# A change to a kernel

A Trainium2 kernel in raw Bass. Each change is traced through the code before it is run; then its result is given, and at the end why.

## The inputs

From the reference program:

~~~python
D_MODEL = 2048
BATCH = 1
SEQ = 256
DEPTH = 1
RET_HEADS = 4
RET_HEAD_DIM = 256
RET_WIDTH = RET_HEADS * RET_HEAD_DIM
RET_CHUNK = 128
RET_ROPE_THETA = 10000.0
MOBA_HEADS = 8
MOBA_HEAD_DIM = 128
MOBA_WIDTH = MOBA_HEADS * MOBA_HEAD_DIM
MOBA_BLOCK = 256
MOBA_TOPK = 3
MOBA_Q_CHUNK = 64
ROPE_THETA = 500000.0
ROT_DIM = MOBA_HEAD_DIM // 4
D_FF = 5632
CONV_WIDTH = 3
EPS = 1e-6
IN_SIZES = (RET_WIDTH, RET_WIDTH, RET_WIDTH, RET_WIDTH,
            MOBA_WIDTH, MOBA_WIDTH, MOBA_WIDTH,
            D_MODEL, D_MODEL)
IN_TOTAL = sum(IN_SIZES)
BRANCH_WIDTH = 1024
N_BRANCH = 3
A_HEADS = 8
A_KV_HEADS = 2
A_HEAD_DIM = 128
A_WIDTH = A_HEADS * A_HEAD_DIM
IDX_HEADS = 16
IDX_DIM = 64
TOPK_MAX = 256
IDX_SCALE = (IDX_DIM ** -0.5) * (IDX_HEADS ** -0.5)
A_SCALE = A_HEAD_DIM ** -0.5
B_HEADS = 8
B_Q_RANK = 512
B_KV_RANK = 256
B_NOPE = 128
B_ROPE = 64
B_QK_DIM = B_NOPE + B_ROPE
B_V = 128
B_WIDTH = B_HEADS * B_V
B_SCALE = B_QK_DIM ** -0.5
ROPE_THETA_2 = 10000.0
def setup_inputs(seed=0):
    out = dict(first_inputs(seed))
    for name, value in second_inputs(seed + 1).items():
        if name != "x":
            out[name + "_2"] = value
    return out
def setup_inputs(seed=0):
    import zlib
    import numpy as np
    out = dict(_drawn_inputs(seed))
    spreads = {}
    factors = {'ret_norm_w': 3.061,
     'conv_b': 6.304,
     'norm_g_2': 5.932,
     'mem_norm_g_2': 8.0,
     'a_q_norm_g_2': 8.0,
     'a_k_norm_g_2': 8.0,
     'b_q_lat_norm_g_2': 8.0,
     'b_kv_lat_norm_g_2': 8.0,
     'b_q_norm_g_2': 8.0,
     'b_k_norm_g_2': 8.0,
     'c_q_norm_g_2': 8.0,
     'c_k_norm_g_2': 8.0}
    for name, (base, spread) in spreads.items():
        noise = np.random.default_rng([zlib.crc32(name.encode()), seed]).standard_normal(out[name].shape)
        drawn = base * np.exp(spread * noise) if base else spread * noise
        out[name] = __import__('jax').numpy.asarray(drawn.astype(out[name].dtype))
    for name, factor in factors.items():
        out[name] = (out[name] * factor).astype(out[name].dtype)
    return out
~~~

## The kernel

This version passes the check below. Parts that the changes do not touch are left out, as marked.

~~~python
from contextlib import ExitStack
import concourse.bass as bass
import numpy as np
from concourse import mybir
F32 = mybir.dt.float32
F32R = mybir.dt.float32r
I32 = mybir.dt.int32
ALU = mybir.AluOpType
ACT = mybir.ActivationFunctionType
AX_X = mybir.AxisListType.X
ds = bass.ds
P = 128
D = 2048
S = 256
T = S // P
FF = 5632
CH = 512
GK = 2
KT = D // P
RING = 4
# ... lines 21 to 25 left out
NCH = D // CH
GD = KT // GK
GW = W // P // GK
# ... lines 29 to 31 left out
CAUS = 3 * P
# ... lines 33 to 43 left out
GROUP0, PROD0 = {}, {}
_g = _n = 0
for _name, _groups, _prods in PHASES:
    GROUP0[_name], PROD0[_name] = _g, _n
    _g, _n = _g + _groups, _n + _prods
GROUPS = _g
MOBA0, RET0, C0, A0, B0, HEADS = 0, 8, 12, 16, 24, 28
PAR = {}
def _columns(table, *widths):
    at = 0
# ... lines 54 to 62 left out
def make_constants():
# ... lines 64 to 72 left out
    for h in range(4):
        lg = np.log1p(-np.exp2(-5.0 - h))
        own = np.where(tri, np.exp(lg * np.maximum(i[:, None] - i[None, :], 0)), 0)
# ... lines 76 to 95 left out
    put("lo", np.tile(low, 4)[:, None])
    put("hi", np.tile(high, 4)[:, None])
# ... lines 98 to 101 left out
class At:
    def __init__(self, base, i=0, per=0):
        self.base, self.i, self.per = base, i, per
    def count(self, k=0):
        return self.base + k + self.i * self.per if self.per else self.base + k
    def slot(self, k):
        return (self.base + k) % RING
    def turn(self, k):
        n = (self.base + k) // RING
        return n + self.i * (self.per // RING) if self.per else n
class Chain:
    def __init__(self, wait, sem):
        self.wait, self.sem, self.total, self.k, self.i, self.per = wait, sem, 0, 0, 0, 0
    def link(self, ins):
        self.k += 1
        ins.then_inc(self.sem, 1)
        self.wait(self.sem, self.total + self.k + self.i * self.per if self.per else self.total + self.k)
# ... lines 119 to 123 left out
    def leave(self, n):
        assert self.k == self.per, (self.k, self.per)
        self.total, self.k, self.i, self.per = self.total + n * self.per, 0, 0, 0
def build(nc, x_in, mem_in, w_stream, params, final_w, pos_pack, constants, out):
    with ExitStack() as ctx:
        def sem(name):
            return ctx.enter_context(nc.semaphore(name))
        START = DMA_SCRATCH + P
        cursor = [START]
        def take(nbytes):
            at = cursor[0]
            cursor[0] += nbytes
            return at
        def sb(name, shape, dt, at):
            return nc.alloc_sbuf_tensor_at(name, shape, dt, offset=at)
        KB = 1024
        at_x, at_ht, at_pa, at_pb, at_u2 = take(16 * KB), take(32 * KB), take(36 * KB), take(16 * KB), take(16 * KB)
        at_u0, at_u1 = take(16 * KB), take(16 * KB)
        X = sb("X", [P, T, D], F32, at_x)
        HT = sb("HT", [P, KT, 2, S], F32R, at_ht)
        PA = sb("PA", [P, T, 4096], F32, at_pa)
        PAC = sb("PAC", [P, 8, T, CH], F32, at_pa)
        PB = sb("PB", [P, T, D], F32, at_pb)
# ... lines 147 to 152 stand in the diff
        MERGED = {"merged1": sb("MERGED1", [P, T, D], F32, at_pb), "merged2": sb("MERGED2", [P, T, D], F32, at_pa + 20 * KB)}
        at_sgx = take(16 * KB)
        SGX = sb("SGX", [P, NCH * T * CH], F32, at_sgx)
        QB = sb("QB", [P, T, 1536], F32, at_pa)
        KVB = sb("KVB", [P, T, 2048], F32, at_u0)
        U = [sb("U0", [P, 8, 2, S], F32R, at_u0), sb("U1", [P, 8, 2, S], F32R, at_u1),
             sb("U2", [P, 8, 2, S], F32R, at_u2)]
        ACTT = sb("ACTT", [P, FT, 2, S], F32R, at_u0)
        FINALW = sb("FINALW", [P, D], F32, at_u0 + 8 * KB)
        FU = sb("FU", [P, FT, S + 2], F32, at_u1)
        FY = sb("FY", [P, FT, S], F32, at_u1 + 4160)
        FA = sb("FA", [P, FT, S], F32, at_pa + 16 * KB)
        FP = sb("FP", [P, FT, S], F32, at_pa + 20 * KB)
        DECAY = sb("DECAY", [P, 4, CAUS], F32, at_u2 + 8 * KB)
# ... lines 167 to 171 left out
        LATT = sb("LATT", [P, 6, 2, S], F32R, at_sgx + 4 * KB)
        SG = {"merge_moba": sb("SG_MOBA", [P, T, CH], F32, at_u2), "merge_c": sb("SG_C", [P, T, CH], F32, at_u2 + 12 * KB),
# ... lines 174 to 181 left out
        SC = sb("SC", [P, 512], F32, at_x + 8 * KB)
        PR = sb("PR", [P, 512], F32, at_x + 10 * KB)
        PT = sb("PT", [P, 512], F32, at_x + 12 * KB)
        OF = sb("OF", [P, T, 256], F32, at_x + 14 * KB)
# ... lines 186 to 202 left out
        RAW = sb("RAW", [P, RING, GK, CH], F32, take(16 * KB))
        WH = sb("WH", [P, RING, GK, CH], F32R, take(16 * KB))
        WL = sb("WL", [P, RING, GK, CH], F32R, take(16 * KB))
# ... lines 206 to 221 left out
        PS = ctx.enter_context(nc.psum_tensor("PS", [P, 8, 512], F32))
# ... lines 223 to 227 left out
        def par(name, k=0, n=1):
            o = k + PAR[name][0]
            return PARAM[:, ds(o, n)]
# ... lines 231 to 235 left out
        IK, IW, KV_LAT, KPE = slice(0, 64), 64, slice(80, 336), slice(336, 400)
        PB_KV, PB_Z, PB_KPE = slice(512, 768), 768, slice(768 + W, 768 + W + 64)
        def rows(dram):
            return dram.rearrange("(t p) d -> p t d", p=P)
        raw_landed = [sem(f"raw_landed{s}") for s in range(RING)]
        hi_split = sem("hi_split")
        lo_split = sem("lo_split")
        group_used = sem("group_used")
        prod_free = sem("prod_free")
# ... lines 245 to 248 left out
        ffn_silu = sem("ffn_silu")
        ffn_prod = sem("ffn_prod")
        ffn_hi = sem("ffn_hi")
        ffn_lo = sem("ffn_lo")
        x_first = [sem(f"x_first{c}") for c in range(NCH)]
# ... lines 254 to 259 stand in the diff
        mem_lo = sem("mem_lo")
        ident_made = sem("ident_made")
        norm_consts = sem("norm_consts")
        x_begun = sem("x_begun")
        half_split = sem("half_split")
        tables_loaded = sem("tables_loaded")
# ... lines 266 to 276 left out
        tr_lo = sem("tr_lo")
# ... lines 278 to 342 left out
        TR = {"h1": 0, "merged1": 16, "h2": 32, "h3": 48, "lat": 64, "merged2": 70}
        BIAS_AT = (3, 5, 8, 11, 13, 15)
        SPLIT_FIRST = (1, 1, 2, 3, 4, 6, 8, 11)
        def pairs_ahead(q):
            return [k for k in range(2 * q + 2 if q else 0, 2 * q + 4) if k < KT]
        PAIRS = 8
        TWOS = PAIRS // 2
        TOPK_AT = 4 * TWOS + 2
# ... lines 351 to 356 stand in the diff
        last_tiles = [12, 13, 14, 15]
        @block.sync
        def _(sp):
            stream = w_stream.rearrange("g p (k n) -> g p k n", k=GK)
            def load(g, g_index, slot):
                sp.dma_start(RAW[:, slot], stream[g_index].rearrange("g p k n -> (g p) k n")).then_inc(raw_landed[slot], 16)
            half = CH // 2
            sp.dma_start(X[:, :, 0:half], rows(x_in)[:, :, 0:half]).then_inc(x_begun, 16)
            sp.dma_start(X[:, :, half:CH], rows(x_in)[:, :, half:CH]).then_inc(x_first[0], 16)
            for g in range(1, RING):
                load(g, ds(g, 1), g)
# ... lines 368 to 377 stand in the diff
        @block.gpsimd
        def _(pool):
            def hold(sem, value):
                pool.wait_ge(sem, value)
                pool.sem_inc(pool_held, 1)
            ch = Chain(hold, pool_chain)
            link = ch.link
            def rstd(n, ready, done_sem, value, ms=MS):
                hold(ready, value)
                link(pool.tensor_tensor(ms[:, 0:n], ms[:, 0:n], con("eps")[:, 0:n], ALU.add))
                ins = pool.tensor_tensor(ms[:, 0:n], ms[:, 0:n], con("half")[:, 0:n], ALU.pow)
                if done_sem is None:
# ... lines 390 to 392 left out
            def rotate(x1, x2, cos, sin, t1, t2, last_sem):
# ... lines 394 to 397 left out
                link(pool.tensor_tensor(x1, x1, t1, ALU.subtract))
                pool.tensor_tensor(x2, x2, t2, ALU.add).then_inc(last_sem, 1)
# ... lines 400 to 450 left out
            hold(head_out, RET0 + 4 + 1)
            hold(pos_loaded, 32)
            with pool.Fori(0, NCH) as i:
                for seg in range(3):
                    hold(dist_used, At(seg + 1, i, 3).count())
                    q = POSB[:, ds(i * 8 + (32 if seg else 0), 8)].unsqueeze(2).broadcast_to([P, 8, P])
                    k = POSB[:, 64 + (P if seg == 2 else 0):64 + (P if seg == 2 else 0) + P].unsqueeze(1).broadcast_to([P, 8, P])
                    pool.tensor_tensor(DI[:], q, k, ALU.subtract).then_inc(dist_ready, 1)
            def low_splits(name, first, end):
                g = At(GROUP0[name])
                for j in range(first + RING, end + RING):
                    hold(hi_split, g.count(j + 1))
                    hold(lo_split, g.count(j))
                    s = g.slot(j)
                    pool.tensor_tensor(WL[:, s], RAW[:, s], WH[:, s].bitcast(F32), ALU.subtract).then_inc(lo_split, 1)
            low_splits("up_ret", GW, POOL_SPLITS)
            rstd(2, norm_ms, norm_rstd, 2, XR[:, 2:4])
            rstd(2, norm_ms, norm_rstd, 3)
# ... lines 469 to 474 stand in the diff
                ch.enter(h, 3)
                hold(qk_tr, At(C0, h, 1).count(1))
                link(pool.tensor_copy(QK[:, 0], PB[:, :, ds(h * 256, 256)]))
                pool.tensor_copy(QK[:, 1], CKV[:, :, ds(h * 256, 256)]).then_inc(qk_raw, 1)
                rstd(4, qk_ms, None, At(0, h, 1).count(1))
# ... lines 480 to 482 left out
            hold(prod_free, 2 + PROD0["b_proj"])
            hold(head_out, C0 + 4 + 1)
            link(pool.tensor_copy(QK[:, 1, :, 0:64], PAC[:, 7, :, IK]))
            pool.tensor_copy(QK[:, 1, :, 64:P], PAC[:, 7, :, IK]).then_inc(idx_fixed, 1)
            with pool.Fori(0, 2) as i:
                for p in range(2):
                    hold(idx_tr, At(1 + p, i, 2).count())
                    src = PAC[:, ds(i + 5, 1), :, 2 * p * P:2 * (p + 1) * P].rearrange("p a t d -> p (a t) d")
                    pool.tensor_copy(QK[:, 0], src).then_inc(idx_fixed, 1)
            def inverse_roots(ms):
                eps, half = [con(n)[:, 0:ms.shape[1] * ms.shape[2]].rearrange("p (t h) -> p t h", t=ms.shape[1])
                             for n in ("eps", "half")]
                link(pool.tensor_tensor(ms, ms, eps, ALU.add))
# ... lines 496 to 540 left out
        def _(pe):
            def group(g, j, body):
                pe.wait_ge(lo_split, g.count(j + 1))
                body(g.slot(j)).then_inc(group_used, 1)
            def rows_product(g, n, j, q, nq, left, cols=CH):
                pair = 2 * (n % 2)
                def body(slot):
                    for kk in range(GK):
                        k = q * GK + kk
                        for t in range(T):
                            hi, lo = left[:, k, 0, t * P:(t + 1) * P], left[:, k, 1, t * P:(t + 1) * P]
                            o = PS[:, pair + t, 0:cols]
                            pe.matmul(o, hi, WH[:, slot, kk, 0:cols], start=k == 0, stop=False)
                            pe.matmul(o, hi, WL[:, slot, kk, 0:cols], start=False, stop=False)
                            ins = pe.matmul(o, lo, WH[:, slot, kk, 0:cols], start=False, stop=k == nq * GK - 1)
                    return ins
                group(g, j, body)
            def product(g, n, j, nq, left, steps=None, before=None, cols=CH):
                pe.wait_ge(prod_free, n.count(1))
# ... lines 560 to 572 left out
            def product_loop(name, iters, parts, steps=None, first=0):
                with pe.Fori(first, iters) as i:
                    products(name, parts, i, steps)
# ... lines 576 to 578 left out
            def transposes(name, src, ks):
                for k in ks:
                    at = TR[name] + k
                    if at >= 4:
                        pe.wait_ge(tr_lo, at - 3)
# ... lines 584 to 586 left out
            def as_it_arrives(name, src):
                def before(q):
# ... lines 589 to 592 left out
                    pe.wait_ge(tr_lo, TR[name] + 2 * q + 2)
# ... lines 594 to 603 left out
            def head_scores(br, H):
                pe.wait_ge(qkt_ready, H.count(1))
                last = len(br["d"]) - 1
                if br is RET:
# ... lines 608 to 612 left out
                    pe.sem_inc(pt_done, 1)
# ... lines 614 to 666 left out
            def first_group():
# ... lines 668 to 685 left out
                ins.then_inc(group_used, 1)
# ... lines 687 to 696 left out
            def moba_step(i, p):
                for r in range(2):
                    H = At(MOBA0 + r, i, 2)
                    if p - 8 * r == 3:
                        pe.wait_ge(qk_tr, H.count(2))
                        pe.sem_inc(qkt_ready, 1)
# ... lines 703 to 708 left out
            def ret_step(i, p):
                H = At(RET0, i, 1)
                st = head_steps(RET, H, lambda s: PA[:, s, ds(i * 256 + 2 * W, 256)], (None, 6, None, 7, None))
                if p == 6:
                    pe.wait_ge(head_out, H.count(1))
                    pe.wait_ge(qk_tr, H.count(2))
                    pe.sem_inc(qkt_ready, 1)
# ... lines 716 to 731 left out
            def out_steps(name, chunks):
                def before(p):
                    if p < GD:
                        pe.wait_ge(tr_lo, TR[name] + 2 * p + 2)
# ... lines 736 to 741 left out
            pe.sem_inc(tr_done, FT * TURNED)
# ... lines 743 to 749 left out
            def ffn_up(g, u, j, before=None):
                bank = 0 if u.base % 2 else 2
                for q in range(GD):
                    if before:
                        before(q)
                    def body(slot):
                        for kk in range(GK):
                            k = q * GK + kk
                            for t in range(T):
                                hi, lo = HT[:, k, 0, t * P:(t + 1) * P], HT[:, k, 1, t * P:(t + 1) * P]
                                o = PS[:, bank + t, :]
                                pe.matmul(o, hi, WH[:, slot, kk, :], start=k == 0, stop=False)
                                pe.matmul(o, hi, WL[:, slot, kk, :], start=False, stop=False)
                                ins = pe.matmul(o, lo, WH[:, slot, kk, :], start=False, stop=k == KT - 1)
                        return ins
                    group(g, j + q, body)
            def ffn_down(g, j, blk, banks, free):
                for c in range(NCH):
                    free(c)
                    for q in range(2):
                        if c == 0:
                            pe.wait_ge(ffn_lo, blk.count(q + 1))
                        def body(slot):
                            for kk in range(GK):
                                k = q * GK + kk
                                for t in range(T):
                                    hi, lo = ACTT[:, k, 0, t * P:(t + 1) * P], ACTT[:, k, 1, t * P:(t + 1) * P]
                                    o = PS[:, banks[c] + t, :]
                                    pe.matmul(o, hi, WH[:, slot, kk, :], start=k == 0, stop=False)
                                    pe.matmul(o, hi, WL[:, slot, kk, :], start=False, stop=False)
                                    ins = pe.matmul(o, lo, WH[:, slot, kk, :], start=False, stop=k == FT - 1)
                            return ins
                        group(g, j + 2 * c + q, body)
            g0 = GROUP0["ffn"]
            def h2_rest(q):
                pe.wait_ge(tr_lo, TR["h2"] + 2 * q + 2)
                if q == GD - 1:
                    pe.sem_inc(tr_done, HALF)
            ffn_up(At(g0), At(0), 0, h2_rest)
            pe.wait_ge(prod_free, 2 + PROD0["mem1"])
# ... lines 790 to 817 left out
            def h3_steps(p):
                if p == 9:
                    pe.wait_ge(norm_rows, 4)
                transposes("h3", ROWS, h3_tiles(p))
            straight("mem2", 2, GD, MEMT, h3_steps)
            def h3_rest(p):
                if p < GD:
                    pe.wait_ge(tr_lo, TR["h3"] + 2 * p + 2)
# ... lines 826 to 832 stand in the diff
                st = head_steps(CMEM, H, lambda s: CKV[:, s, ds(i * 256 + W, 256)],
                                (None, 9, None, 13, None) if turned else (None, 9, 11, 12, 14))
                if p == 9:
                    pe.wait_ge(head_out, H.count(1))
                if p in st:
                    st[p]()
                if p == 9 and turned:
                    pe.sem_inc(pt_done, 1)
            product_loop("a_proj", 3, [(GD, HT)] * 2, c_step)
            for m, cols in ((0, CH), (1, LASTA)):
                product(At(GROUP0["a_proj"] + 6 * GD), At(PROD0["a_proj"] + 6 + m), m * GD, GD, HT,
                        lambda p: c_step(3, p), None, cols)
# ... lines 845 to 876 left out
            pe.wait_ge(tr_lo, TR["lat"] + 6)
# ... lines 878 to 895 left out
            def pair_scores(H):
                pe.wait_ge(qkt_ready, H.count(1))
                pe.wait_ge(head_out, H.count(1))
                cols = (slice(0, P), slice(P, CAUS))
# ... lines 900 to 948 left out
            pe.sem_inc(tr_done, FT * TURNED)
# ... lines 950 to 952 left out
            pe.wait_ge(prod_free, n.count(1))
            for q in range(GD - 1):
                rows_product(g, n.base, (NCH - 1) * GD + q, q, GD, HT)
            def last_body(slot):
                for t in range(T):
                    for kk in range(GK):
                        k = (GD - 1) * GK + kk
                        hi, lo = HT[:, k, 0, t * P:(t + 1) * P], HT[:, k, 1, t * P:(t + 1) * P]
# ... lines 961 to 969 left out
        def _(act):
            ch = Chain(act.wait_ge, act_chain)
            link = ch.link
            def split(g, j):
                act.wait_ge(raw_landed[g.slot(j)], g.turn(j) * 16 + 16)
# ... lines 975 to 981 left out
            def evacuations(name, g, i, p, per_iter, dst, func=ACT.Copy, inv=None):
                if p % GD == GD - 1:
                    c = p // GD
                    n = At(PROD0[name] + c, i, per_iter)
                    act.wait_ge(group_used, g.count(p + 1))
                    pair = 2 * (n.base % 2)
                    o = dst(i * (per_iter * CH) + c * CH if n.per else c * CH)
                    if inv is not None:
                        scaled_by_x(o, pair, func, inv).then_inc(prod_free, 1)
                    else:
                        act.activation(o, PS[:, pair:pair + 2, :], func).then_inc(prod_free, 1)
# ... lines 993 to 1017 left out
            def transposed(name, dst, ks, gain):
                for k in ks:
                    at = TR[name] + k
# ... lines 1021 to 1162 left out
            def bias_step(i, p):
# ... lines 1164 to 1169 left out
                act.activation(BE[:].rearrange("p (b q) s -> p b (q s)", b=2), PS[0:64, 4:6, :], ACT.Copy).then_inc(bias_copied, 1)
# ... lines 1171 to 1175 left out
            def merged_hi(chunks, c):
                act.wait_ge(merged_turned, chunks + c + 1)
                ks = slice(FT * c, FT * c + FT)
                act.activation(HT[:, ks, 0, :], MT[:, ks], ACT.Copy).then_inc(tr_hi, FT)
            for p in range(NCH * GW):
# ... lines 1181 to 1183 left out
                if p % GW == 1:
                    cols = slice(p // GW * CH, (p // GW + 1) * CH)
                    act.dma_start(X[:, :, cols], rows(x_in)[:, :, cols]).then_inc(x_loaded, 16)
# ... lines 1187 to 1191 left out
            def chunk_squares(c):
                act.wait_ge(prod_free, 2 + PROD0["out1"] + c + 1)
# ... lines 1194 to 1199 left out
            for p in range(NCH * GD):
# ... lines 1201 to 1207 left out
                if 22 <= p < 30:
                    act.wait_ge(mem_turned, 16)
                    for k in (2 * p - 44, 2 * p - 43):
                        act.activation(MEMT[:, k, 0, :], MEMX[:, k], ACT.Copy,
                                       scale=par("mem", k)).then_inc(mem_hi, 1)
# ... lines 1213 to 1224 left out
            def taps(u, feature, blk):
# ... lines 1226 to 1228 left out
                for f in range(FT):
                    act.activation(FY[:, f, :], FU[:, f, 2:S + 2], ACT.Identity, scale=par("conv", feature * 4 + (4 * f + 2)),
                                   bias=par("conv", feature * 4 + (4 * f + 3))).then_inc(ffn_tap, 1)
# ... lines 1232 to 1234 left out
            def block_hi(half, n):
                act.wait_ge(ffn_prod, half.count(n + 1))
                act.activation(ACTT[:, 2 * n:2 * n + 2, 0, :], FP[:, 2 * n:2 * n + 2], ACT.Copy).then_inc(ffn_hi, 1)
# ... lines 1238 to 1249 left out
            def block(b):
                g = At(g0 + 2 * GD, b, 3 * GD)
                for p in range(3 * GD):
# ... lines 1253 to 1255 left out
                    if p in (9, 11):
                        act.wait_ge(group_used, g.count())
# ... lines 1258 to 1265 left out
            for p in range(GD):
# ... lines 1267 to 1270 left out
                if p in (4, 6):
                    act.wait_ge(group_used, g.count())
# ... lines 1273 to 1276 left out
            for p in range(2 * GD):
# ... lines 1278 to 1290 left out
                if p >= 8 and p % 2 == 0:
                    cols = slice((p // 2 - 4) * CH, (p // 2 - 3) * CH)
                    act.dma_start(rows(x_scratch)[:, :, cols], X[:, :, cols]).then_inc(x_stored, 16)
                transposed("h3", HT, h3_tiles(p), "norm2")
                if p == 2 * GD - 1:
                    turned_hi(2, (8, 9), "norm2")
                evacuations("mem2", g, 0, p, 2, lambda c: CKV[:, :, 2 * CH + c:3 * CH + c], ACT.Copy, XR[:, 2:4])
# ... lines 1298 to 1307 stand in the diff
                    act.dma_start((BIASL if part else BIAS)[r:r + 32].rearrange("p h (s k) -> p h s k", s=3),
                                  bias_scratch[h:h + 8].rearrange("h s p k -> p h s k")).then_inc(bias_loaded, 16)
            act.wait_ge(prod_free, 2 + PROD0["a_proj"])
            act.activation(PB[:, :, W:2 * W], PB[:, :, W:2 * W], ACT.Silu).then_inc(gate_ready, 1)
            def c_step(i, p):
                if p == 0:
# ... lines 1314 to 1320 left out
            def c_block(i):
                g = At(GROUP0["a_proj"], i, 2 * GD)
                for p in range(2 * GD):
                    split(g, p + RING)
                    if p % GD == GD - 1:
                        c = p // GD
                        dst = PAC[:, ds(i * 2 + c, 1)].rearrange("p a t n -> p (a t) n")
                        evacuate(At(PROD0["a_proj"] + c, i, 2), g.count(p + 1), dst)
# ... lines 1329 to 1337 left out
            def index_step(p):
                m = p // 4
                if p % 4 == 1 and m < TWOS:
# ... lines 1341 to 1343 left out
                    act.activation(QKT[:, 0], PS[:, 4, :].rearrange("p (c s) -> p c s", c=2), ACT.Copy).then_inc(idx_ready, 1)
# ... lines 1345 to 1360 left out
            act.wait_ge(prod_free, 2 + PROD0["b_proj"])
            for p in range(3 * GD):
                g = At(GROUP0["b_proj"])
                split(g, p + RING)
                if p == 9:
                    act.wait_ge(prod_free, 2 + PROD0["b_proj"] + 1)
# ... lines 1367 to 1371 left out
            act.sem_inc(a_ms, 1)
# ... lines 1373 to 1378 left out
            def latent_steps(p):
                if p == 2:
                    act.activation(PB[:, :, PB_Z:PB_Z + W], PB[:, :, PB_Z:PB_Z + W], ACT.Silu).then_inc(gate_ready, 1)
# ... lines 1382 to 1394 left out
            def square_q(c):
                act.wait_ge(prod_free, 2 + n0 + c + 1)
                cols = slice(c * CH, (c + 1) * CH)
                return act.activation(SQQ[:, :, cols], QB[:, :, cols], ACT.Square, scale=scale)
            def square_k(c):
                act.wait_ge(prod_free, 2 + n0 + 3 + c + 1)
                src = KVB[:, :, c * CH:(c + 1) * CH].rearrange("p t (h d) -> p t h d", h=2)[:, :, :, 0:P]
                return act.activation(SQK[:, :, 2 * c:2 * c + 2, :], src, ACT.Square, scale=scale)
            for p in range(10):
                split(At(g0), p + RING)
                if p == 0:
                    act.wait_ge(head_out, A0 + 8 + 1)
                    act.wait_ge(prod_free, 2 + n0)
# ... lines 1408 to 1419 left out
            def b_step(i, p):
                H = At(B0, i, 1)
                if p == 2 and not isinstance(i, int):
                    act.wait_ge(qk_tr, H.count(2))
                    act.activation(BQT[:, 0:2, :], BQT[:, 0:2, :], ACT.Copy, scale=par("bqn"))
                    act.activation(BQT[:, 2:4, :], BQT[:, 2:4, :], ACT.Copy, scale=par("bkn")).then_inc(qkt_ready, 1)
                elif p == 2:
# ... lines 1427 to 1429 left out
                    act.activation(BQT[:, 4:6, :], PS[:, 6, :].rearrange("p (a s) -> p a s", a=2), ACT.Copy).then_inc(qkt_ready, 1)
# ... lines 1431 to 1437 left out
                elif p == 7:
                    act.wait_ge(pt_done, H.count(1))
                    act.activation(BPT[:], PS[:, 4:6, 0:CAUS], ACT.Copy).then_inc(pt_ready, 1)
                elif p == 10:
                    act.wait_ge(ot_done, H.count(1))
                    act.activation(U[2][:, ds(i * 2, 2), 0, :], PS[:, 7, :].rearrange("p (r s) -> p r s", r=2),
                                   ACT.Copy).then_inc(ot_hi, 1)
# ... lines 1445 to 1469 left out
        def _(dve):
# ... lines 1471 to 1493 left out
            def transposed(name, dst, ks, gain):
                for k in ks:
                    at = TR[name] + k
                    dve.wait_ge(tr_hi, at + 1)
                    hi, ps = dst[:, k, 0, :].bitcast(F32), PS[:, 4 + at % 4, 0:S]
# ... lines 1499 to 1589 left out
            def head_output(br, H, h):
# ... lines 1591 to 1593 left out
                for c in range(nd):
                    u = U[br["u"]]
                    hi, lo = u[:, ds(h * nd + c, 1), 0, :].bitcast(F32), u[:, ds(h * nd + c, 1), 1, :]
# ... lines 1597 to 1614 left out
            for b in range(4):
                own = slice(32 * b, 32 * b + 32)
# ... lines 1617 to 1680 left out
            def merge(name, iters, chunks, merged, links=0, steps=None, apart=False, first=None):
                add = name == "merge_a"
# ... lines 1683 to 1732 left out
                link(dve.tensor_scalar(hot, DI[:], con("lo"), None, ALU.is_ge))
                dve.scalar_tensor_tensor(out=hot, in0=DI[:], scalar=con("hi"), in1=hot.bitcast(F32), op0=ALU.is_lt,
                                         op1=ALU.mult).then_inc(onehot, 1)
# ... lines 1736 to 1743 left out
            def up_chunk(name, merged, chunks, c, between=None):
                n, end = PROD0[name] + c, GROUP0[name] + (c + 1) * GW
                cols = slice(c * CH, (c + 1) * CH)
# ... lines 1747 to 1763 left out
            def merged_lo(name, c):
                ks = slice(FT * c, FT * c + FT)
                dve.wait_ge(tr_hi, TR[name] + FT * c + FT)
                dve.tensor_tensor(HT[:, ks, 1, :], MT[:, ks], HT[:, ks, 0, :].bitcast(F32), ALU.subtract).then_inc(tr_lo, FT)
# ... lines 1768 to 1776 left out
            dve.wait_ge(prod_free, 2 + PROD0["up_ret"])
            merged_chunks("up_ret", "merged1", 0)
            dve.wait_ge(lo_split, GROUP0["up_ret"] + POOL_SPLITS + RING)
            def residual(name, p):
                c = p // GD
                n = PROD0[name] + c
                dve.wait_ge(group_used, GROUP0[name] + p + 1)
# ... lines 1784 to 1791 left out
            for p in range(POOL_SPLITS - NCH * GW, NCH * GD):
# ... lines 1793 to 1797 left out
                if 22 <= p < 30:
                    for k in (2 * p - 44, 2 * p - 43):
                        dve.wait_ge(mem_hi, k + 1)
                        dve.scalar_tensor_tensor(out=MEMT[:, k, 1, :], in0=MEMX[:, k], scalar=par("mem", k),
                                                 in1=MEMT[:, k, 0, :].bitcast(F32), op0=ALU.mult, op1=ALU.subtract).then_inc(mem_lo, 1)
                if p % GD == GD - 1:
                    residual("out1", p).then_inc(prod_free, 1)
            for p in range(GD):
                if p < DVE_MEM0:
                    split(At(GROUP0["mem0"]), p + RING)
                if p == 1:
                    dve.wait_ge(x_sq, 1)
                    dve.tensor_reduce(MS[:, 0:T], MSC[:], AX_X, ALU.add).then_inc(norm_ms, 1)
# ... lines 1811 to 1817 left out
            dve.wait_ge(lo_split, GROUP0["mem0"] + GD + RING)
            def up_turn(u, end, parts):
                dve.wait_ge(group_used, end)
# ... lines 1821 to 1828 left out
            def conv(f, tile, feature):
# ... lines 1830 to 1833 left out
                dve.scalar_tensor_tensor(out=y, in0=z[:, 0:S], scalar=par("conv", feature * 4 + 4 * f), in1=y,
                                         op0=ALU.mult, op1=ALU.add).then_inc(ffn_conv, 1)
# ... lines 1836 to 1842 left out
            def block_lo(half, n):
                dve.wait_ge(ffn_hi, half.count(n + 1))
                dve.tensor_tensor(ACTT[:, 2 * n:2 * n + 2, 1, :], FP[:, 2 * n:2 * n + 2], ACTT[:, 2 * n:2 * n + 2, 0, :].bitcast(F32),
                                  ALU.subtract).then_inc(ffn_lo, 1)
            def down_add(c, bank, end):
                dve.wait_ge(group_used, end)
                o = X[:, :, c * CH:(c + 1) * CH]
                dve.tensor_tensor(o, PS[:, bank:bank + 2, :], o, ALU.add).then_inc(down_added, 1)
# ... lines 1851 to 1897 left out
            dve.sem_inc(x_done, 1)
            dve.wait_ge(fw_loaded, 16)
            for p in range(2 * GD):
# ... lines 1901 to 1903 left out
                    scaled_rows(X, X, p - 1, FINALW[:]).then_inc(x_done, 1)
                if p == 6:
                    dve.wait_ge(norm_rstd, 5)
                    for t in range(T):
                        scaled_rows(ROWS, X, t, inv=MST[:, 0, 0]).then_inc(norm_rows, 1)
# ... lines 1909 to 1918 stand in the diff
                    dve.tensor_tensor(BIAS[:, half], BIAS[:, half], BIASL[:, half], ALU.add)
            dve.wait_ge(gate_ready, 2)
            def mem_turn(H, a):
                dve.wait_ge(qk_fixed, H.count(1))
                src = QK[32 * a:32 * a + 32].rearrange("p z t d -> p (z t d)").rearrange("p (n s) -> p n s", s=P)
                dst = QKR.rearrange("p z t c s -> p (z t c) s")
# ... lines 1925 to 1928 left out
            def c_block(i):
                turned = rows_turned(CMEM, i)
                st = head_steps(CMEM, At(C0, i, 1), At(8, i, 1), i, lambda t: PB[:, t, ds(i * 256 + W, 256)],
# ... lines 1932 to 1948 left out
            masked, left = SC, OF[:].rearrange("p t d -> p (t d)")
# ... lines 1950 to 1962 left out
            dve.wait_ge(prod_free, 2 + PROD0["b_proj"])
            for p in range(3 * GD):
                split(At(GROUP0["b_proj"]), p + RING)
                if p % 4 < 2 and 4 <= p < TOPK_AT:
# ... lines 1967 to 1975 left out
                    if c:
                        dve.sem_inc(idx_sum, 1)
                if p == TOPK_AT - 2:
# ... lines 1979 to 1982 left out
                    dve.tensor_copy(PB[:, :, PB_KPE], PAC[:, 7, :, KPE]).then_inc(lat_rows, 1)
                if p >= TOPK_AT:
                    topk_round(p - TOPK_AT)
            for p in range(GD):
# ... lines 1987 to 1995 left out
                if p in (5, 6):
                    half = BIAS[:, (p - 5) * 4:(p - 4) * 4]
                    dve.tensor_tensor(half, half, SC[:, 0:CAUS].unsqueeze(1).broadcast_to([P, REL_HEADS // 2, CAUS]),
                                      ALU.add).then_inc(sel_ready, 1)
# ... lines 2000 to 2015 left out
            for p in range(10):
                split(At(GROUP0["b_up"]), p + RING)
                if p == 6:
                    dve.wait_ge(bq_sq, 1)
                    dve.tensor_reduce(MST[:, 0].rearrange("p t h -> p (t h)"), SQQ[:].rearrange("p t (h d) -> p (t h) d", d=192),
                                      AX_X, ALU.add).then_inc(bq_ms, 1)
            dve.wait_ge(bk_sq, 1)
            dve.tensor_reduce(MST[:, 1].rearrange("p t h -> p (t h)"), SQK[:].rearrange("p t h d -> p (t h) d"),
                              AX_X, ALU.add).then_inc(bk_ms, 1)
# ... lines 2025 to 2036 left out
            def b_step(i, p):
                H = At(B0, i, 1)
                own, ahead = not (isinstance(i, int) and i == 0), not (isinstance(i, int) and i == NCH - 1)
# ... lines 2040 to 2090 left out
def lay_out(x):
    w_in, w_in2 = x["w_in"][0], x["w_in_2"][0]
    stream = np.empty((GROUPS, P, GK * CH), np.float32)
    at = [0]
# ... lines 2095 to 2136 left out
    def par(name, value):
        o, n = PAR[name]
        pack[:, o:o + n] = value
# ... lines 2140 to 2183 left out
~~~

## The check

Each version is built for the chip and then run in the instruction-level simulator with its race detector on. The run must end, and the outputs must be finite and agree with the reference within bounds. A version can fail by a data race, a semaphore race, a deadlock, NaN or inf, wrong values, a read of memory that it has not written, or a refusal by the build. The simulator fills memory that was never written with NaN and refuses most reads of bytes that still belong to an earlier tile.

## Change 1, to the kernel above

~~~diff
--- before.py
+++ after.py
@@ -147,6 +147,14 @@
         ROWS = sb("ROWS", [P, T, D], F32, at_pa)
         MEMR = sb("MEMR", [P, T, D], F32, at_pa + 16 * KB)
         HROWS = sb("HROWS", [P, KT // 2, S], F32, at_pa + 24 * KB)
+        HBLK = HROWS[:].rearrange("p (q e) (t s) -> p q e t s", e=2, t=T)
+        TX = [sb(f"TX{n}", [P, 3, CH], F32, at) for n, at in enumerate((at_pa, at_pa + 24 * KB))]
+        SUMH = sb("SUMH", [P, 4, 4, P], F32R, at_pa + 8 * KB)
+        SUML = sb("SUML", [P, 4, 4, P], F32R, at_pa + 16 * KB)
+        SUMR = sb("SUMR", [P, 4, 4, P], F32, at_u0)
+        TXH = sb("TXH", [P, 2, 3, CH], F32R, at_x)
+        TXL = sb("TXL", [P, 2, 3, CH], F32R, at_u0)
+        ZU = [sb(f"ZU{n}", [P, CH], F32, at) for n, at in enumerate((at_x + 12 * KB, at_x + 14 * KB, at_pa + 32 * KB, at_pa + 34 * KB))]
         MEMT = sb("MEMT", [P, KT, 2, S], F32R, at_pb)
         MEMX = sb("MEMX", [P, KT, S], F32, at_pa)
         MQKV = sb("MQKV", [P, T, 3 * W], F32, at_pb)
@@ -254,6 +262,18 @@
         x_loaded = sem("x_loaded")
         mem_turned = sem("mem_turned")
         rows_half = sem("rows_half")
+        rows_scaled = sem("rows_scaled")
+        sums_made = sem("sums_made")
+        sums_hi = sem("sums_hi")
+        sums_lo = sem("sums_lo")
+        t1_made = sem("t1_made")
+        t2_made = sem("t2_made")
+        tx_made = sem("tx_made")
+        tx_hi = sem("tx_hi")
+        tx_lo = sem("tx_lo")
+        tx_used = sem("tx_used")
+        z_copied = sem("z_copied")
+        combined = sem("combined")
         merged_turned = sem("merged_turned")
         merged_gated = sem("merged_gated")
         mem_hi = sem("mem_hi")
@@ -351,6 +371,15 @@
         HALF = KT // 2
         def h3_tiles(p):
             return range(2 * p - 18, 2 * p - 16) if 9 <= p < 13 else ()
+        M1, M2, M3, M4, M5, M6, M7, C22 = range(8)
+        own = 2 * (PROD0["c_proj"] % 2)
+        other = 2 - own
+        BANK = {M1: 4, M2: 5, M5: 6, M3: 7, M6: own, M7: own + 1, M4: other, C22: other + 1}
+        HALFWAY = 2 * GD
+        PAIR_Q = (4, 0, 5, 1, 6, 2, 7, 3)
+        def seven_of(j):
+            i = (j - HALFWAY) // 2
+            return i // 2 if 0 <= i < GD and i % 2 == 0 else None
         TURNED = NCH - 1
         DVE_MEM0 = 3
         POOL_SPLITS = NCH * GW + 1
@@ -368,10 +397,22 @@
                 for c in ((), (1,), (), (2, 3))[g]:
                     cols = slice(c * CH, (c + 1) * CH)
                     sp.dma_start(X[:, :, cols], rows(x_in)[:, :, cols]).then_inc(x_first[c], 16)
-            with sp.Fori(1, GROUPS // RING) as r:
-                for s in range(RING):
-                    sp.wait_ge(lo_split, r * RING + (s + 1 - RING))
-                    load(None, ds(r * RING + s, 1), s)
+            paired = GROUP0["c_proj"] + HALFWAY
+            assert paired % RING == 0
+            def rounds(first, last):
+                with sp.Fori(first // RING, last // RING) as r:
+                    for s in range(RING):
+                        sp.wait_ge(lo_split, r * RING + (s + 1 - RING))
+                        load(None, ds(r * RING + s, 1), s)
+            rounds(RING, paired)
+            for j in range(2 * GD):
+                s = seven_of(HALFWAY + j - RING)
+                if s is not None:
+                    sp.wait_ge(tx_made, s + 1)
+                sp.wait_ge(lo_split, paired + j + 1 - RING)
+                load(None, ds(paired + j % 2 * GD + PAIR_Q[j // 2], 1), j % RING)
+            sp.wait_ge(tx_made, GD // 2)
+            rounds(paired + 2 * GD, GROUPS // RING * RING)
             for g in range(GROUPS // RING * RING, GROUPS):
                 sp.wait_ge(lo_split, g + 1 - RING)
                 load(g, ds(g, 1), g % RING)
@@ -469,6 +510,26 @@
             low_splits("mem0", DVE_MEM0, GD)
             rstd(2, norm_ms, norm_rstd, 4)
             rstd(2, norm_ms, norm_rstd, 5, MST[:, 0, 0])
+            hold(rows_scaled, 1)
+            a11, a12, a21, a22 = [HBLK[:, :, e, t, :] for t in range(T) for e in range(2)]
+            s1, s2, s3, s4 = [SUMR[:, n] for n in range(4)]
+            link(pool.tensor_tensor(s1, a21, a22, ALU.add))
+            link(pool.tensor_tensor(s2, s1, a11, ALU.subtract))
+            link(pool.tensor_tensor(s3, a11, a21, ALU.subtract))
+            pool.tensor_tensor(s4, a12, s2, ALU.subtract).then_inc(sums_made, 1)
+            hold(sums_made, 1)
+            for s in range(GD // 2):
+                g, j = At(GROUP0["c_proj"]), HALFWAY + 4 * s
+                a, b = g.slot(j), g.slot(j + 1)
+                hold(raw_landed[a], g.turn(j) * 16 + 16)
+                hold(raw_landed[b], g.turn(j + 1) * 16 + 16)
+                if s >= 2:
+                    hold(tx_lo, s - 1)
+                b11, b12, b22 = RAW[:, a, 0], RAW[:, b, 0], RAW[:, b, 1]
+                link(pool.tensor_tensor(TX[s % 2][:, 2], b22, b12, ALU.subtract))
+                pool.tensor_tensor(b12, b12, b11, ALU.subtract).then_inc(t1_made, 1)
+                hold(t1_made, s + 1)
+                pool.tensor_tensor(TX[s % 2][:, 0], b22, b12, ALU.subtract).then_inc(t2_made, 1)
             hold(x_stored, 16 * NCH)
             hold(prod_free, 2 + PROD0["a_proj"])
             with pool.Fori(0, 4) as h:
@@ -826,7 +887,58 @@
                 if p == GD - 1:
                     pe.sem_inc(tr_done, HALF)
             products("c_proj", [(GD, HT)] * 2, 0, None, h3_rest)
-            product_loop("c_proj", 2, [(GD, HT)] * 2, first=1)
+            gc, nc0 = At(GROUP0["c_proj"]), PROD0["c_proj"]
+            def block_products(o, left, wide, start, stop):
+                (hi, lo), (bh, bl) = left, wide
+                pe.matmul(o, hi, bh, start=start, stop=False)
+                pe.matmul(o, hi, bl, start=False, stop=False)
+                return pe.matmul(o, lo, bh, start=False, stop=stop)
+            def tile(k, t):
+                cols = slice(t * P, (t + 1) * P)
+                return HT[:, k, 0, cols], HT[:, k, 1, cols]
+            def eight(q, j, first, last):
+                for c, outs in enumerate(((M2, M4), (M3, C22))):
+                    def body(slot):
+                        for kk in range(GK):
+                            for t in range(T):
+                                ins = block_products(PS[:, BANK[outs[t]], :], tile(q * GK + kk, t), (WH[:, slot, kk], WL[:, slot, kk]),
+                                                     first and outs[t] == C22 and kk == 0, last and kk == GK - 1)
+                        return ins
+                    group(gc, j + c, body)
+            def seven(q, j, s, first, last):
+                a, b = gc.slot(j), gc.slot(j + 1)
+                def sums(n):
+                    return SUMH[:, n, q - 4, :], SUML[:, n, q - 4, :]
+                def wide(slot, kk):
+                    return WH[:, slot, kk], WL[:, slot, kk]
+                def extra(n):
+                    return TXH[:, s % 2, n], TXL[:, s % 2, n]
+                k = GK * q
+                parts = {M1: (tile(k, 0), wide(a, 0)), M2: (tile(k + 1, 0), wide(a, 1)), M3: (sums(3), wide(b, 1)),
+                         M4: (tile(k + 1, 1), extra(1)), M5: (sums(0), wide(b, 0)), M6: (sums(1), extra(0)), M7: (sums(2), extra(2))}
+                for m in (M1, M2, M5, M3, M6, M7, M4):
+                    if m == M1:
+                        pe.wait_ge(lo_split, gc.count(j + 1))
+                    if m == M5:
+                        pe.wait_ge(lo_split, gc.count(j + 2))
+                    if m == M6:
+                        pe.wait_ge(tx_lo, s + 1)
+                        if first:
+                            pe.wait_ge(prod_free, nc0 + 3)
+                    if m == M4 and first:
+                        pe.wait_ge(prod_free, nc0 + 4)
+                    ins = block_products(PS[:, BANK[m], :], *parts[m], first, last and m in (M1, M5, M6, M7))
+                    if m in (M2, M3):
+                        ins.then_inc(group_used, 1)
+                    if m == M4:
+                        ins.then_inc(tx_used, 1)
+            pe.wait_ge(sums_lo, 1)
+            for i, q in enumerate(PAIR_Q):
+                j = HALFWAY + 2 * i
+                if i % 2 == 0:
+                    seven(q, j, i // 2, i == 0, i == GD - 2)
+                else:
+                    eight(q, j, i == 1, i == GD - 1)
             def c_step(i, p):
                 H = At(C0, i, 1)
                 turned = rows_turned(CMEM, i)
@@ -1298,10 +1410,25 @@
             act.wait_ge(x_stored, 16 * NCH)
             for p in range(4 * GD):
                 g = At(GROUP0["c_proj"])
+                s = seven_of(p + RING) if p % 2 else None
+                if s is not None:
+                    act.wait_ge(t1_made, s + 1)
                 split(g, p + RING)
                 if p < 3:
                     turned_hi(2, (10 + 2 * p, 11 + 2 * p), "norm2")
-                evacuations("c_proj", g, 0, p, 4, lambda c: PB[:, :, c:c + CH])
+                if p == 9:
+                    act.wait_ge(sums_made, 1)
+                    act.activation(SUMH[:], SUMR[:], ACT.Copy).then_inc(sums_hi, 1)
+                if s is not None:
+                    act.wait_ge(tx_made, s + 1)
+                    if s >= 2:
+                        act.wait_ge(tx_used, s - 1)
+                    act.activation(TXH[:, s % 2], TX[s % 2][:], ACT.Copy).then_inc(tx_hi, 1)
+                if p < HALFWAY:
+                    evacuations("c_proj", g, 0, p, 4, lambda c: PB[:, :, c:c + CH])
+                if p == 4 * GD - 3:
+                    act.wait_ge(tx_used, GD // 2)
+                    act.activation(ZU[0][:], PS[:, BANK[M1], :], ACT.Copy).then_inc(z_copied, 1)
                 if p % 2 and p < 4 * RING:
                     part, r = p // 8, 32 * (p // 2 % 4)
                     h = 32 * part + 8 * (p // 2 % 4)
@@ -1909,10 +2036,54 @@
                 transposed("h3", HT, h3_tiles(p), "norm2")
                 if 8 <= p:
                     rows_turn_half(4, ((), (0, 1), (2, 3), (4, 5), (6, 7), (8, 9, 10), (11, 12, 13), (14, 15))[p - 8])
+            z, u2, u3, u4 = [part[:] for part in ZU]
+            def add(o, m, x):
+                return dve.tensor_tensor(o, PS[:, BANK[m], :], x, ALU.add)
+            def c_out(t, c):
+                return PB[:, t, (2 + c) * CH:(3 + c) * CH]
             for p in range(4 * GD):
                 if p < 4:
                     turned_lo("h3", (8 + 2 * p, 9 + 2 * p), "norm2")
+                    for k in (8 + 2 * p, 9 + 2 * p):
+                        o = HROWS[:, k - HALF]
+                        dve.wait_ge(tr_lo, TR["h3"] + k + 1)
+                        ins = dve.tensor_scalar(o, o, par("norm2", k), None, ALU.mult)
+                    if p == 3:
+                        ins.then_inc(rows_scaled, 1)
                 split(At(GROUP0["c_proj"]), p + RING)
+                s = seven_of(p + RING) if p % 2 else None
+                if p == 10:
+                    dve.wait_ge(sums_hi, 1)
+                    dve.tensor_tensor(SUML[:], SUMR[:], SUMH[:].bitcast(F32), ALU.subtract).then_inc(sums_lo, 1)
+                if s is not None:
+                    dve.wait_ge(t2_made, s + 1)
+                    a = At(GROUP0["c_proj"]).slot(p + RING - 1)
+                    dve.tensor_tensor(TX[s % 2][:, 1], RAW[:, a, 1], TX[s % 2][:, 0], ALU.subtract).then_inc(tx_made, 1)
+                if p % 2 == 0 and p and seven_of(p + RING - 2) is not None:
+                    s = seven_of(p + RING - 2)
+                    dve.wait_ge(tx_hi, s + 1)
+                    dve.wait_ge(sums_lo, 1)
+                    dve.tensor_tensor(TXL[:, s % 2], TX[s % 2][:], TXH[:, s % 2].bitcast(F32), ALU.subtract).then_inc(tx_lo, 1)
+                if p == 4 * GD - 3:
+                    dve.wait_ge(z_copied, 1)
+                    add(u2, M6, z).then_inc(combined, 1)
+                    dve.wait_ge(combined, 1)
+                    add(u3, M7, u2)
+                    add(u4, M5, u2).then_inc(combined, 1)
+                    dve.wait_ge(combined, 2)
+                    dve.sem_inc(prod_free, 1)
+                    add(u2, M5, u3).then_inc(combined, 1)
+                if p == 4 * GD - 2:
+                    dve.wait_ge(group_used, GROUP0["c_proj"] + p + 1)
+                    add(c_out(0, 0), M2, z)
+                    add(c_out(1, 0), M4, u3)
+                if p == 4 * GD - 1:
+                    dve.wait_ge(group_used, GROUP0["c_proj"] + p + 1)
+                    dve.wait_ge(combined, 3)
+                    add(c_out(0, 1), M3, u4)
+                    add(c_out(1, 1), C22, u2).then_inc(combined, 1)
+                    dve.wait_ge(combined, 4)
+                    dve.sem_inc(prod_free, 1)
                 if p in (26, 28):
                     dve.wait_ge(bias_loaded, 128)
                     half = slice((p - 26) * 2, (p - 26) * 2 + 4)
~~~

### Trace

1. Hunks in order.
 - Buffers: HBLK (a view of HROWS), TX0/TX1 (6 KB each, at pa+0 and pa+24 KB), SUMH (pa+8), SUML (pa+16), SUMR (u0+0, 8 KB), TXH (x+0, 12 KB), TXL (u0+0, 12 KB), ZU0..3 (x+12, x+14, pa+32, pa+34).
 - Twelve new semaphores.
 - Constants: M1..M7, C22, BANK, PAIR_Q, `seven_of`.
 - sync: the load loop is split and the last 16 c_proj groups are reordered.
 - Pool: operand sums and B combinations, with RAW rewritten in place.
 - PE: `eight` and `seven` replace a product loop.
 - ACT: SUMH, TXH, the ZU0 copy; evacuations only for p < 16.
 - DVE: scaling of HROWS, SUML, TX[1], TXL, the final adds, two `prod_free` increments.

2. Algebra. With t the row block and e the k parity, `a11, a12, a21, a22` come out in that order. The sums are s1=a21+a22, s2=s1-a11, s3=a11-a21, s4=a12-s2. Slot a holds B11,B21 and slot b holds B12,B22. TX[2]=B22-B12, b12 becomes T1=B12-B11, TX[0]=B22-T1, TX[1]=B21-TX[0]. This is the Winograd form with T4 negated, so C21=u3+M4, which `add(c_out(1, 0), M4, u3)` gives. u2=M1+M6, u3=u2+M7, u4=u2+M5, and the new u2=u3+M5 serves C22. The parts pair s4 with B22, s1 with T1, s2 with T2, s3 with T3. All agree.

3. Is each k covered once? PAIR_Q=(4,0,5,1,6,2,7,3): even positions are q 4..7 (`seven`), matching HROWS k 8..15 and index `q - 4`; odd positions are q 0..3 (`eight`). Load j reads `paired + j % 2 * GD + PAIR_Q[j // 2]`: j=0 is chunk 2 q4, j=1 chunk 3 q4, j=15 chunk 3 q3. Order and slots match PE's `gc.slot(j)`, given the assertion on `paired`, whose number rests on left-out phases.

4. PSUM flags. Every M of the first `seven` gets start=True, each in its own bank. C22 first appears in the first `eight` with kk=0, where start is true only for it. M2, M3 and M4 then accumulate. The Trainium skill's PSUM page says a first_mm clear covers a whole bank; no two live groups share one, so nothing is cleared by mistake.

5. Is the `own`/`other` pair free when reused? Product n waits for n+1 and its evacuation raises the count to n+3. M6/M7 wait for nc0+3 (product 0 evacuated at ACT p=7), and M4 waits for nc0+4 (p=15). Can ACT reach p=15? Its split of group 19 needs group 15 used, which precedes `seven`. Banks 4..7 held h3 transposes; `h3_rest` waits tr_lo to TR+16 first. Closed.

6. In-place T1. ACT p=13 handles j=17, s=0, and waits t1_made 1 before the split; DVE's split follows hi_split. Pool forms T3 first and links, then writes T1, then holds t1_made before T2. RAW reuse: sync at load j=4 waits tx_made 1, and tx_made follows t2_made and DVE's read of `RAW[:, a, 1]`. The last `seven` (s=3) is covered by the wait for 4 before `rounds`. Pool's raw_landed waits therefore precede the next increment of that slot.

7. Cycle search. DVE p=3 gives rows_scaled; Pool gives sums_made; ACT p=9; DVE p=10 gives sums_lo; PE waits for it only after group 15. At p=13: ACT splits 17, DVE splits 17 and makes tx_made 1, ACT writes TXH, and DVE p=14 makes TXL after splitting 18, whose raw data needs no tx semaphore. PE `seven` s=0 increments group_used at M2 and M3 before its tx_lo wait. Middle trip, p=21, s=2: ACT waits tx_used 1, Pool holds tx_lo 1; both come from s=0. Last, p=25, s=3: likewise one pair behind. No cycle.

8. Buffer reuse. TX1 overlaps HROWS: Pool reads the sums, holds sums_made, and only then writes; ACT's reads of HROWS precede tr_hi and DVE's precede rows_scaled. DVE scales in place only after `tr_lo >= TR + k + 1`, so lo is not computed from scaled data. TXL overlaps SUMR: DVE waits sums_lo, and SUMR's readers (Pool, ACT and DVE) precede that. TXL also overlaps FINALW, which DVE read in mem2; its `x_done` increments there lead through ACT's `norm_ms` and Pool's `norm_rstd` 5 back to DVE's wait, ahead of TXL. TX0 overlaps ROWS, whose PE transposes precede the tr_lo chain.

9. at_x. Does X still hold data? ACT waits `x_stored, 16 * NCH` before the loop, and ZU1 follows z_copied. Pool's QK copies follow prod_free for a_proj. One doubt stays: BIASL is loaded by DMA at p=9..15 and read at p=26 and 28, and ACT's x_stored wait in front of this loop could hint that the load lands in X. The placement of BIAS, BIASL and CKV is left out, so an overlap with TXH, TXL or ZU cannot be settled from the print.

10. The end. ACT p=29 waits tx_used 4, after which M1, M5, M6, M7 are final. PE's last `eight` writes banks 5 and 7 and the `other` pair, while ACT reads 4 and DVE reads 6 and `own`: disjoint. u3 and u4 follow combined 1; prod_free rises after combined 2, when M6 and M7 have been read, freeing `own` for product nc0+4. At p=30 group_used +31 covers M2/M4; at p=31 +32 covers M3/C22. The second prod_free follows combined 4. ACT waits for 2+PROD0["a_proj"]=nc0+6 before it evacuates a_proj, so the two engines' increments are ordered.

11. Operands. Pool touches only SBUF; DVE takes one PSUM tensor per add; F32R operands are written as F32R by ACT or DVE; all start at partition 0. ZU ends at pa+36 KB, the region's end. Names `own`, `z`, `add` are bound locally where the printed code reuses them.

12. Weighing. No fault follows from the printed lines. The riskiest new access is Pool's in-place write of b12, closed by `act.wait_ge(t1_made, s + 1)` and sync's tx_made wait. The remaining risk is the unseen placement of BIASL against TXH, which would be a data race. The forecast is a pass.

Verdict before the run: it passes the check (chance of passing: 66 in 100).

### Result

The version passed the check. It also gave the right result on a Trainium2 chip.

## Why change 1 passed

A near version failed with a data race:

~~~text
RaceCondition: Single-core race (core 0)
WRITE(RAW_120) without proper synchronization with prior op READ(RAW_120) which is Pool instruction #189, but this WRITE is only synchronized with Pool instructions through #187. The current op is SDMA packets on HWDGE queue of SP (qSPDynamicHW) engines 0,1,2,3,4,5,6,7,8,9,10,11,12,13,14,15 (#572 on engine 0).
Prior Instruction I-790 :  PL TensorTensor out=[dt.float32@RAW_120_set+1024:[[4096, 128], [1, 512]]] in=[dt.float32@RAW_120_set+1024:[[4096, 128], [1, 512]], dt.float32@RAW_120_set:[[4096, 128], [1, 512]]] op=AluOpType.subtract  update:S[t1_made]++1
[cut]
~~~

From that version to this one:

~~~diff
--- before.py
+++ after.py
@@ -412,4 +412,5 @@
                 sp.wait_ge(lo_split, paired + j + 1 - RING)
                 load(None, ds(paired + j % 2 * GD + PAIR_Q[j // 2], 1), j % RING)
+            sp.wait_ge(tx_made, GD // 2)
             rounds(paired + 2 * GD, GROUPS // RING * RING)
             for g in range(GROUPS // RING * RING, GROUPS):
~~~

The easiest place to break is the reload of `RAW` after the last seven-product pair. Pool reads `b11` in slot a and rewrites `b12` in slot b, and DVE reads `RAW[:, a, 1]`. Slot a's `lo_split` waits for none of these.

Inside the paired loop, `seven_of(HALFWAY + j - RING)` gives s=0 at j=4 and 5, s=1 at 8 and 9, s=2 at 12 and 13. The pair s=3 sits in loads 12 and 13, so its slots are refilled only by `rounds(paired + 2 * GD, ...)`, which waits on `lo_split` alone. `sp.wait_ge(tx_made, GD // 2)` waits for 4. `tx_made` follows DVE's wait on `t2_made`, hence T1 and T2.

The near version lacks just that line. Its message sets an SP DMA write of `RAW` against a Pool read by I-790, the T1 subtract that increments `t1_made`. Its operands are elements 0 and 1024 of a 4096-element row: slots 0 and 1. Pool was covered through #187 only, #189 not. The message does not print s or the written slot; likely s=3 and slot 0, since ACT's `t1_made` wait before splitting slot 1 already orders T1 there.

The rule comes from the code and the message: a ring reload must wait for every compute instruction that reads the slot, on whichever engine.

The trace in hindsight. The forecast was right. Step 6 decided it: the "wait for 4 before `rounds`" is the line that the near version lacks.

Step 7 is false in "likewise one pair behind": s=3 waits `tx_used` 2 and `tx_lo` 2, which come from s=1, two sevens behind. No cycle follows from that.

Step 3 rested on left-out phases for `paired`, and step 9 left open where BIASL and CKV lie against TXH, TXL and ZU. The pass settles step 9's doubt for the checker, and the chip run gave the right result.

To carry over. When a new reader is added to a ring slot and only the loads inside one loop wait for it, check which later loop refills the last slots read, and whether its wait covers that reader too.
